# A change to a kernel

A Trainium2 kernel in raw Bass. Each change is traced through the code before it is run; then its result is given, and at the end why.

## The inputs

From the reference program:

~~~python
D_MODEL = 1024
BATCH = 1
SEQ = 256
DEPTH = 1
MEM_LEN = 256
MOBA_HEADS = D_MODEL // 128
MOBA_HEAD_DIM = 64
MOBA_WIDTH = MOBA_HEADS * MOBA_HEAD_DIM
MOBA_BLOCK = 256
MOBA_TOPK = 3
MOBA_Q_CHUNK = 32
GLA_HEADS = 4
GLA_VAL_DIM = (D_MODEL // 2) // GLA_HEADS
GLA_KEY_DIM = GLA_VAL_DIM // 2
GLA_K_WIDTH = GLA_HEADS * GLA_KEY_DIM
GLA_V_WIDTH = GLA_HEADS * GLA_VAL_DIM
GLA_GATE_RANK = 16
GLA_GATE_TEMP = 16.0
GLA_CHUNK = 64
MIX_WIDTH = MOBA_WIDTH + GLA_V_WIDTH
IN_SPLITS = (MOBA_WIDTH, MOBA_WIDTH, MOBA_WIDTH, GLA_K_WIDTH, GLA_K_WIDTH, GLA_V_WIDTH, GLA_V_WIDTH, GLA_GATE_RANK)
IN_WIDTH = 3 * MOBA_WIDTH + 2 * GLA_K_WIDTH + 2 * GLA_V_WIDTH + GLA_GATE_RANK
XATTN_HEADS = 4
XATTN_HEAD_DIM = D_MODEL // XATTN_HEADS
D_FF = 4 * D_MODEL
LN_EPS = 1e-5
RMS_EPS = 1e-6
DEEPNORM_ALPHA = (2.0 * DEPTH) ** 0.25
DEEPNORM_BETA = (8.0 * DEPTH) ** -0.25
kernel_name = "hymba_moba_gla_deepnorm_layer"
_drawn_inputs = setup_inputs
def setup_inputs(seed: int = 0) -> dict:
    key = jax.random.key(seed)
    ks = jax.random.split(key, 32)
    f32 = jnp.float32
    def nrm(k, shape, fan_in, gain=1.0):
        return jax.random.normal(k, shape, f32) * (gain * fan_in ** -0.5)
    L = DEPTH
    b = DEEPNORM_BETA
    in_gains = (1.0, 1.0, b, 1.0, 1.0, b, 1.0, 1.0)
    pieces = [nrm(ks[10 + i], (L, D_MODEL, w), D_MODEL, g) for i, (w, g) in enumerate(zip(IN_SPLITS, in_gains))]
    w_in = jnp.concatenate(pieces, axis=-1)
    xkv = jnp.concatenate([nrm(ks[20], (L, D_MODEL, D_MODEL), D_MODEL), nrm(ks[21], (L, D_MODEL, D_MODEL), D_MODEL, b)], axis=-1)
    return {
        "x": jax.random.normal(ks[0], (BATCH, SEQ, D_MODEL), f32),
        "mem": jax.random.normal(ks[1], (BATCH, MEM_LEN, D_MODEL), f32),
        "w_in": w_in,
        "w_gate_up": nrm(ks[2], (L, GLA_GATE_RANK, GLA_K_WIDTH), GLA_GATE_RANK),
        "b_gate": 0.1 * jax.random.normal(ks[3], (L, GLA_K_WIDTH), f32),
        "gla_norm_g": 1.0 + 0.02 * jax.random.normal(ks[4], (L, GLA_VAL_DIM), f32),
        "w_mix_o": nrm(ks[5], (L, MIX_WIDTH, D_MODEL), MIX_WIDTH, b),
        "ln1_g": 1.0 + 0.02 * jax.random.normal(ks[6], (L, D_MODEL), f32),
        "ln1_b": 0.02 * jax.random.normal(ks[7], (L, D_MODEL), f32),
        "w_xq": nrm(ks[8], (L, D_MODEL, D_MODEL), D_MODEL),
        "w_xkv": xkv,
        "w_xo": nrm(ks[9], (L, D_MODEL, D_MODEL), D_MODEL, b),
        "ln2_g": 1.0 + 0.02 * jax.random.normal(ks[22], (L, D_MODEL), f32),
        "ln2_b": 0.02 * jax.random.normal(ks[23], (L, D_MODEL), f32),
        "w_ff1": nrm(ks[24], (L, D_MODEL, D_FF), D_MODEL, b),
        "w_ff2": nrm(ks[25], (L, D_FF, D_MODEL), D_FF, b),
        "ln3_g": 1.0 + 0.02 * jax.random.normal(ks[26], (L, D_MODEL), f32),
        "ln3_b": 0.02 * jax.random.normal(ks[27], (L, D_MODEL), f32),
    }
def setup_inputs(seed=0):
    import zlib
    import numpy as np
    out = dict(_drawn_inputs(seed))
    spreads = {}
    factors = {'w_gate_up': 2.839,
     'b_gate': 7.089,
     'gla_norm_g': 25.296,
     'ln1_g': 2.716,
     'ln1_b': 2.861,
     'ln2_g': 7.664,
     'ln2_b': 7.863,
     'ln3_g': 7.821,
     'ln3_b': 8.73}
    for name, (base, spread) in spreads.items():
        noise = np.random.default_rng([zlib.crc32(name.encode()), seed]).standard_normal(out[name].shape)
        drawn = base * np.exp(spread * noise) if base else spread * noise
        out[name] = __import__('jax').numpy.asarray(drawn.astype(out[name].dtype))
    for name, factor in factors.items():
        out[name] = (out[name] * factor).astype(out[name].dtype)
    return out
~~~

## The kernel

This version passes the check below. Parts that the changes do not touch are left out, as marked.

~~~python
from contextlib import ExitStack
import numpy as np
import concourse.bass as bass
from concourse import mybir
D = 1024
S = 256
P = 128
HA, DA = 8, 64
HG, DK, DV = 4, 64, 128
CHUNK = 64
RANK = 16
HX, DX = 4, 256
F = 4 * D
GATE_TEMP = 16.0
LN_EPS, RMS_EPS = 1e-5, 1e-6
ALPHA = 2.0 ** 0.25
QA, KA, VA, QG, KG, VG, RG, GL = 0, 512, 1024, 1536, 1792, 2048, 2560, 3072
LEVELS = [64, 32, 16, 8, 4, 2, 1]
SLOPES = [2.0 ** (-8.0 * (h + 1) / HA) for h in range(HA)]
LN_COLS = [D, D, 768]
MASKED = -1e36
C_ID, C_DIST, C_MASK = 0, P, P + 3 * P
N_CONST = C_MASK + len(LEVELS) * P
G = 8
def shape_constants():
    c = np.zeros((P, N_CONST), np.float32)
    c[:, C_ID:C_ID + P] = np.eye(P)
    q, k = np.arange(P)[:, None], np.arange(S)[None, :]
    c[:, C_DIST:C_DIST + P] = np.where(k[:, :P] <= q, k[:, :P] - q, MASKED)
    c[:, C_DIST + P:C_DIST + 3 * P] = np.where(k <= q + P, k - q - P, MASKED)
    s, t = np.arange(P)[:, None], np.arange(P)[None, :]
    for n, w in enumerate(LEVELS):
        own = (s // (2 * w) == t // (2 * w)) & (s % (2 * w) < w) & (t % (2 * w) >= w)
        c[:, C_MASK + n * P:C_MASK + (n + 1) * P] = own
    return c
CHUNKS = [
    ("w_in", "cols", QG), ("w_in", "cols", QA), ("w_in", "cols", KA), ("w_in", "cols", VA),
    ("w_in", "cols", VG), ("w_in", "cols", RG),
    ("w_xkv", "cols", 0), ("w_xkv", "cols", 512), ("w_xkv", "cols", 1024),
    ("w_mix_o", "rows", 0), ("w_mix_o", "rows", 512),
    ("w_xkv", "cols", 1536),
    ("w_xq", "cols", 0), ("w_xq", "cols", 512),
    ("w_xo", "rows", 0), ("w_xo", "rows", 512),
]
N_FRONT = len(CHUNKS)
C_FF1_0, C_FF1_1, C_FF2_0, C_LOOP = N_FRONT, N_FRONT + 1, N_FRONT + 2, N_FRONT + 3
C_LAST = C_LOOP + 2 * (G - 2)
MEM_CHUNK = 6
def unit(chunk, half):
    return 1 + 2 * chunk + half + (chunk >= MEM_CHUNK)
MEM_UNIT = unit(MEM_CHUNK, 0) - 1
RAW = 4
POOL_UNITS = [unit(12, 1), unit(C_FF1_0, 1)]
EARLY = 3
def hi_count(u):
    return u + 1 - EARLY
def lo_count(u):
    return u + 1 - EARLY - sum(v <= u for v in POOL_UNITS)
def raw_count(u):
    return 16 * (u // RAW + (u % RAW >= EARLY))
FRONT_FILLS = (
    [("glr", 4), ("qg", 0), ("kg", 1), ("z", 5), ("qa0", 2), ("qa1", 3), ("ka0", 0), ("ka1", 1), ("va0", 2)]
# ... lines 63 to 75 left out
FILL = {}
for _name, _bank in FRONT_FILLS:
    FILL[_name] = (_bank, sum(b == _bank for b, _ in FILL.values()))
CHUNK_END = {0: "kg", 1: "qa1", 2: "ka1", 3: "va1", 4: "vg1", 5: "rg1", 6: "xk1", 7: "xk3", 8: "xv01",
             10: "mo11", 11: "xv11", 12: "xq1", 13: "xq3", 15: "xo11", C_FF1_0: "hid1"}
ROWS_END = {9: 1, 14: 2, C_FF2_0: 3}
FF_BASE = [sum(b == bank for b, _ in FILL.values()) for bank in range(8)]
def build(nc, x, xT, memT, w_in, w_gate_up, b_gate, gla_norm_g, w_mix_o, ln1_g, ln1_b, w_xq, w_xkv,
          w_xo, ln2_g, ln2_b, w_ff1, w_ff2, ln3_g, ln3_b, consts, out):
    f32, f32r, i32 = mybir.dt.float32, mybir.dt.float32r, mybir.dt.int32
    ALU, ACT, AX = mybir.AluOpType, mybir.ActivationFunctionType, mybir.AxisListType
# ... lines 87 to 89 left out
    with ctx:
        def sb(name, shape, dt=f32):
            return ctx.enter_context(nc.sbuf_tensor(name, shape, dt))
        def sem(name):
            return ctx.enter_context(nc.semaphore(name))
# ... lines 95 to 101 left out
        X = sb("X", [P, 2, D])
# ... lines 103 to 116 left out
        stats = sb("stats", [P, 3, 2, 2, 6])
        mv = sb("mv", [P, 3, 2, 2])
        vareps = sb("vareps", [P, 3, 2, 1])
        rstd = sb("rstd", [P, 3, 2, 1])
        cmax = sb("cmax", [P, 2 * HX])
        cneg = sb("cneg", [P, 2 * HX])
        csum = sb("csum", [P, 2 * HX])
        crec = sb("crec", [P, 2 * HX])
        with ExitStack() as first:
            const = first.enter_context(nc.sbuf_tensor("const", [P, N_CONST], f32))
            probs = first.enter_context(nc.sbuf_tensor("probs", [P, HA * 384], f32))
            probsT = first.enter_context(nc.sbuf_tensor("probsT", [P, HA * 384], f32))
            qk = first.enter_context(nc.sbuf_tensor("qk", [P, 2048], f32))
            values = first.enter_context(nc.sbuf_tensor("values", [P, 2048], f32))
            gla = first.enter_context(nc.sbuf_tensor("gla", [P, 2560], f32))
            att = first.enter_context(nc.sbuf_tensor("att", [P, 1536], f32))
            reset = first.enter_context(nc.sbuf_tensor("reset", [P, 512], f32))
            qkdiag = first.enter_context(nc.sbuf_tensor("qkdiag", [P, 512], f32))
# ... lines 135 to 143 left out
        def shared(name, a, b):
            return again[:, at[name] + a:at[name] + b]
# ... lines 146 to 157 left out
        memkT = probs[:, 0:2048].rearrange("p (m s) -> p m s", m=8)
        lng = probs[:, 2048:3072]
        memv = probsT[:, 0:2048].rearrange("p (t n) -> p t n", t=2)
        lnb = probsT[:, 2048:3072]
        cprobs = qk[:, :].rearrange("p (h t m) -> p h t m", h=HX, t=2)
        mem_hi_pieces = [shared("att", 0, 512), shared("att", 512, 1024), shared("att", 1024, 1536),
# ... lines 164 to 174 left out
        def level_mask(n):
            return const[:, C_MASK + n * P:C_MASK + (n + 1) * P].bitcast(i32)
        bank = [ctx.enter_context(nc.psum_tensor(f"bank{b}", [P, 512], f32)) for b in range(8)]
# ... lines 178 to 187 left out
        ln_in = [sem(f"ln_in{n}") for n in range(3)]
        out_done = sem("out_done")
        dve_link, act_link, pool_link = sem("dve_link"), sem("act_link"), sem("pool_link")
        zabs_done, softplus_done, cum_done = map(sem, ("zabs_done", "softplus_done", "cum_done"))
# ... lines 192 to 197 left out
        ssq_done, meansq_done, rms_done, glao_done = map(sem, ("ssq_done", "meansq_done", "rms_done", "glao_done"))
        var_done, rstd_done, ln_done = map(sem, ("var_done", "rstd_done", "ln_done"))
        centred, rest_done = sem("centred"), sem("rest_done")
        xT_hi = sem("xT_hi")
        cneg_done, cexp_done, cprob_done = map(sem, ("cneg_done", "cexp_done", "cprob_done"))
# ... lines 203 to 206 left out
        def wait_full(eng, name):
            b, before = FILL[name]
            eng.wait_ge(bank_full[b], before + 1)
            return bank[b]
        def freed(name):
            return bank_free[FILL[name][0]]
        def wait_out(eng, name):
            b, before = FILL[name]
            eng.wait_ge(bank_free[b], before + 1)
        def wait_lo(eng, u, piece=1):
            if u < EARLY:
                eng.wait_ge(early_lo, 2 * u + piece + 1)
            elif u in POOL_UNITS:
                eng.wait_ge(pool_lo, POOL_UNITS.index(u) + 1)
            else:
                eng.wait_ge(lo_done, lo_count(u))
        def early(act_part, w_part):
            return [act_part[:].rearrange("p a s -> p (a s)"), w_part[:, 0, 0, :], w_part[:, 0, 1, :]]
        def half_view(u):
            return raw[:, u % RAW, :]
        block = ctx.enter_context(nc.Block())
        @block.sync
        def _(sp):
            def chunk_source(c, half):
                name, kind, at = CHUNKS[c]
                w = weights[name]
                if kind == "cols":
                    return w[half * 512:(half + 1) * 512, at:at + 512].rearrange("(a p) n -> p a n", p=P)
                return w[at + half * 256:at + (half + 1) * 256, :].rearrange("(a p) n -> p a n", p=P)
            def load(u, src, tiles):
                if u >= RAW:
                    wait_lo(sp, u - RAW)
                if u == RAW:
                    sp.wait_ge(bank_full[FILL["glr"][0]], 1)
                sp.dma_start(half_view(u).rearrange("p (a n) -> p a n", a=tiles), src).then_inc(raw_in[u % RAW], 16)
            def load_chunk(c):
                for half in range(2):
                    load(unit(c, half), chunk_source(c, half), 4 if CHUNKS[c][1] == "cols" else 2)
            def load_ln(n):
                g, b = ln_rows[n]
                sp.dma_start(lng, g.partition_broadcast(P)).then_inc(ln_in[n], 16)
                sp.dma_start(lnb, b.partition_broadcast(P)).then_inc(ln_in[n], 16)
            for u in range(EARLY):
                src = xT.rearrange("(a p) s -> p a s", p=P) if u == 0 else chunk_source(0, u - 1)
                tiles = src.shape[1] // 2
                for piece in range(2):
                    sp.dma_start(raw[:, u, piece * 1024:(piece + 1) * 1024].rearrange("p (a n) -> p a n", a=tiles),
                                 src[:, piece * tiles:(piece + 1) * tiles, :]).then_inc(early_in[2 * u + piece], 16)
            load_chunk(1)
            sp.dma_start(const[:], consts).then_inc(const_in, 16)
            for c in range(2, 6):
                load_chunk(c)
            load(MEM_UNIT, memT.rearrange("(a p) s -> p a s", p=P), 8)
            load_chunk(6)
            sp.dma_start(X[:], x.rearrange("(t p) n -> p t n", p=P)).then_inc(x_in, 16)
            load_chunk(7)
            load_chunk(8)
            load_chunk(9)
            load_chunk(10)
            sp.wait_ge(bank_full[FILL["pv1"][0]], FILL["pv1"][1] + 1)
            load_ln(0)
            for c in range(11, N_FRONT):
                load_chunk(c)
            ff1_src = [w_ff1[half * 512:(half + 1) * 512, :].rearrange("(a p) n -> p a n", p=P) for half in range(2)]
            def load_ff1(u, g):
                sp.dma_start(raw[:, u % RAW, :].rearrange("p (a n) -> p a n", a=4),
                             ff1_src[u % 2][:, :, bass.ds(g * 512, 512)]).then_inc(raw_in[u % RAW], 16)
            def load_ff2(u, g):
                sp.dma_start(raw[:, u % RAW, :].rearrange("p (a n) -> p a n", a=2),
                             w_ff2[bass.ds(g * 512 + (u % 2) * 256, 256), :].rearrange("(a p) n -> p a n", p=P))\
                    .then_inc(raw_in[u % RAW], 16)
            for c, source, g in ((C_FF1_0, load_ff1, 0), (C_FF1_1, load_ff1, 1), (C_FF2_0, load_ff2, 0)):
                for half in range(2):
                    u = unit(c, half)
                    wait_lo(sp, u - RAW)
                    source(u, g)
                if c == C_FF1_0:
                    sp.wait_ge(ln_done, 4)
                    load_ln(1)
            u0 = unit(C_LOOP, 0)
            with sp.Fori(0, G // 2 - 1) as i:
                for n in range(4):
                    for half in range(2):
                        k = 2 * n + half
                        sp.wait_ge(lo_done, i * 8 + lo_count(u0 + k - RAW))
                        if n % 2 == 0:
                            load_ff1(u0 + k, i * 2 + 2 + n // 2)
                        else:
                            load_ff2(u0 + k, i * 2 + 1 + n // 2)
            for half in range(2):
                u = unit(C_LAST, half)
                wait_lo(sp, u - RAW)
                load_ff2(u, G - 1)
            sp.wait_ge(ln_done, 8)
            load_ln(2)
            for t in range(2):
                c = LN_COLS[2] // 2
                for n, cols in enumerate((slice(0, c), slice(c, 2 * c), slice(2 * c, D))):
                    if n < 2:
                        sp.wait_ge(ln_done, 8 + 2 * t + n + 1)
                    else:
                        sp.wait_ge(rest_done, t + 1)
                    sp.dma_start(out[t * P:(t + 1) * P, cols], X[:, t, cols]).then_inc(out_done, 16)
            sp.wait_ge(out_done, 96)
        @block.gpsimd
        def _(pool):
            pool.memset(minus_half[:], -0.5).then_inc(half_done, 1)
            pool.memset(headsel[:], 0.0).then_inc(pool_link, 1)
            pool.memset(reset[:], 1.0).then_inc(pool_link, 1)
            pool.wait_ge(pool_link, 2)
            pool.memset(headsel[0:64, 0:1], 1.0).then_inc(headsel_done, 1)
            pool.wait_ge(headsel_done, 1)
            pool.memset(headsel[64:128, 1:2], 1.0).then_inc(headsel_done, 1)
            pool.wait_ge(headsel_done, 2)
            pool.memset(reset[:, :].rearrange("p (c s) -> p c s", s=CHUNK)[:, :, 0:1], 0.0).then_inc(reset_done, 1)
            pool.wait_ge(const_in, 16)
            for h in range(HA):
                pool.tensor_scalar(probsT[:, h * 384:(h + 1) * 384], const[:, C_DIST:C_DIST + 384],
                                   SLOPES[h] * DA ** 0.5, None, ALU.mult).then_inc(bias_done, 1)
            wait_out(pool, "qg")
            wait_out(pool, "kg")
            pool.tensor_tensor(qkdiag[:], qgT, kgT, ALU.mult).then_inc(qkdiag_done, 1)
            pool.wait_ge(cum_done, 1)
            pool.memset(att[:, 0:1024], 0.0).then_inc(att_zeroed, 1)
            pool.memset(lev_q[0], 0.0).then_inc(lev_q_zeroed, 1)
            wait_full(pool, "diag")
            pool.memset(lev_q[1], 0.0).then_inc(lev_q_zeroed, 1)
            pool.wait_ge(lev_q_zeroed, 2)
            pool.wait_ge(small_in, 32)
            for t in range(2):
                wait_out(pool, f"rg{t}")
                v = sg[:, t, :].rearrange("p (h n) -> p h n", h=HG)
                pool.tensor_tensor(v, v, gnorm[:, :].unsqueeze(1).to_broadcast([P, HG, DV]), ALU.mult)\
                    .then_inc(gate_done, 1)
            for n in range(len(LEVELS) + 1):
                w = LEVELS[n] if n < len(LEVELS) else P
                def part(v, c):
                    return v.rearrange("p (b c w) -> p b c w", c=2, w=w)[:, :, c, :]
                pool.wait_ge(decay_done, n + 1)
                if n >= 1:
                    pool.wait_ge(lev_done, 3 * n)
                if n >= 2:
                    b, before = FILL[f"lv{n - 2}"]
                    pool.wait_ge(bank_full[b], before + 1)
                if n < 2:
                    pool.wait_ge(bank_full[FILL["score7"][0]], FILL["score7"][1] + 1)
                pool.tensor_tensor(part(lev[n % 2], 0), part(kgT, 0), part(expo[n % 2], 0), ALU.mult).then_inc(lev_done, 1)
                if n == len(LEVELS):
                    pool.tensor_tensor(part(lev[n % 2], 1), part(qgT, 1), part(expo[n % 2], 1), ALU.mult)\
                        .then_inc(lev_done, 1)
                else:
                    for r in range(2):
                        own = slice(64 * r, 64 * r + 64)
                        pool.wait_ge(lev_done, 3 * n + 1 + r)
                        q, e = (v[own, :].rearrange("p (a b c w) -> p a b c w", a=4, c=2, w=w)[:, :, :, 1, :]
                                for v in (qgT, expo[n % 2]))
                        pool.tensor_tensor(lev_q[n % 2][own, :, r, :].rearrange("p a (b w) -> p a b w", w=w), q, e,
                                           ALU.mult).then_inc(lev_done, 1)
            pool.wait_ge(half_done, 1)
            for t in range(2):
                pool.wait_ge(meansq_done, t + 1)
                pool.tensor_tensor(rms[:, 4 * t:4 * t + 4], meansq[:, 4 * t:4 * t + 4], minus_half[:, 0:4], ALU.pow)\
                    .then_inc(rms_done, 1)
            for n in range(3):
                if n == 1:
                    for k, u in enumerate(POOL_UNITS):
                        pool.wait_ge(hi_done, hi_count(u))
                        pool.tensor_tensor(w_lo[:, 0, 1, :], half_view(u), w_hi[:, 0, 1, :].bitcast(f32), ALU.subtract)\
                            .then_inc(pool_lo, 1)
                for t in range(2):
                    pool.wait_ge(var_done, 2 * n + t + 1)
                    pool.tensor_tensor(rstd[:, n, t, :], vareps[:, n, t, :], minus_half[:, 0:1], ALU.pow)\
                        .then_inc(rstd_done, 1)
                    if n == 2:
                        v, rest = X[:, t, LN_COLS[2]:], slice(LN_COLS[2], D)
                        pool.wait_ge(ln_in[2], 32)
                        pool.wait_ge(rstd_done, 5 + t)
                        pool.tensor_scalar(v, v, mv[:, n, t, 0:1], rstd[:, n, t, :], ALU.subtract, ALU.mult)\
                            .then_inc(centred, 1)
                        pool.wait_ge(centred, 2 * t + 1)
                        pool.tensor_tensor(v, v, lng[:, rest], ALU.mult).then_inc(centred, 1)
                        pool.wait_ge(centred, 2 * t + 2)
                        pool.tensor_tensor(v, v, lnb[:, rest], ALU.add).then_inc(rest_done, 1)
        @block.scalar
        def _(act):
            def hi(u, dst, chunk=None):
                act.wait_ge(raw_in[u % RAW], raw_count(u))
                if chunk is not None and chunk >= 2:
                    before = chunk - 2
                    if before in ROWS_END:
                        act.wait_ge(rows_used, ROWS_END[before])
                    elif before in CHUNK_END:
                        wait_full(act, CHUNK_END[before])
                    else:
                        act.wait_ge(bank_full[3], FF_BASE[3] + 1)
                act.copy(dst, half_view(u)).then_inc(hi_done, 1)
            def hi_half(c, half):
                hi(unit(c, half), w_hi[:, c % 2, half, :], c)
            def evacuate(name, dst, scale=None):
                b = wait_full(act, name)
                if scale is None:
                    return act.copy(dst, b[:, :]).then_inc(freed(name), 1)
                return act.mul(dst, b[:, :], scale).then_inc(freed(name), 1)
            act.dma_start(wglr[:], w_in[:, GL:GL + RANK].rearrange("(a p) n -> p a n", p=P)).then_inc(wglr_in, 16)
            act.dma_start(wgu[:], w_gate_up).then_inc(wgu_in, 16)
            act.dma_start(bgate[:], b_gate).then_inc(small_in, 16)
            act.dma_start(gnorm[:], gla_norm_g.partition_broadcast(P)).then_inc(small_in, 16)
            for u, whole in enumerate(early(actA_hi, w_hi)):
                for piece in range(2):
                    act.wait_ge(early_in[2 * u + piece], 16)
                    act.copy(whole[:, piece * 1024:(piece + 1) * 1024], raw[:, u, piece * 1024:(piece + 1) * 1024])\
                        .then_inc(early_hi, 1)
            hi_half(1, 0)
            wait_full(act, "glr")
            act.copy(glrT[:], bank[4][0:RANK, 0:S]).then_inc(freed("glr"), 1)
            hi_half(1, 1)
            evacuate("qg", qgT, DK ** -0.5)
            evacuate("kg", kgT)
            act.wait_ge(zabs_done, 1)
            act.activation(zabs, zabs, ACT.Exp, scale=-1.0).then_inc(act_link, 1)
            act.wait_ge(act_link, 1)
            act.activation(zabs, zabs, ACT.Ln, bias=1.0).then_inc(softplus_done, 1)
            for n in range(2):
                hi_half(2, n)
                evacuate(f"qa{n}", qaT[:, 2 * n:2 * n + 2, :].rearrange("p m s -> p (m s)"))
# ... lines 432 to 434 left out
            def exps(h):
                for t, (a, b) in enumerate(((0, P), (P, 3 * P))):
                    if t == 0:
                        act.wait_ge(score_done, h + 1)
                    else:
                        wait_out(act, f"score{h}")
                    v = probs[:, h * 384 + a:h * 384 + b]
                    act.activation(v, v, ACT.Exp, bias=negmax[:, 2 * h + t:2 * h + t + 1], scale=-1.0,
                                   accum_out=sums[:, 2 * h + t:2 * h + t + 1]).then_inc(exp_done, 1)
            def transposed(h):
                b = wait_full(act, f"pt{h}")
                act.copy(probsT[:, h * 384:(h + 1) * 384], b[:, 0:384]).then_inc(freed(f"pt{h}"), 1)
# ... lines 447 to 466 left out
            def exp_r(t):
                b = wait_full(act, f"rg{t}")
                act.activation(sg[:, t, :], b[:, :], ACT.Exp, scale=-1.0).then_inc(expr_done, 1)
# ... lines 470 to 474 left out
            def mix(n, name):
                b = wait_full(act, name)
                if name.startswith("pv"):
                    dst = actA_hi[:, 2 * n:2 * n + 2, :]
                else:
                    dst = actA_hi[:, 4:8, (n - 2) * P:(n - 1) * P]
                act.copy(dst, b[:, :].rearrange("p (m s) -> p m s", m=dst.shape[1])).then_inc(mix_hi, 1)
# ... lines 482 to 485 left out
            def decay(n):
                act.wait_ge(expo_done, n + 1)
                act.activation(expo[n % 2], expo[n % 2], ACT.Exp, scale=1.0 / GATE_TEMP).then_inc(decay_done, 1)
            def memk(n):
                evacuate(f"xk{n}", memkT[:, 2 * n:2 * n + 2, :].rearrange("p m s -> p (m s)"))
# ... lines 491 to 525 left out
            def piece(k, name=None):
                if name is None:
                    wait_full(act, "av1")
                    wait_out(act, "lv6")
                    src = mem_pieces[k]
                else:
                    src = wait_full(act, name)[:, :]
                act.copy(mem_hi_pieces[k], src).then_inc(mem_hi, 1)
            def xpose(n, name):
                t, c = divmod(n % 4, 2)
                b = wait_full(act, name)
                act.copy(actA_hi[:, 4 * c:4 * c + 4, t * P:(t + 1) * P],
                         b[:, :].rearrange("p (m s) -> p m s", m=4)).then_inc(xT_hi, 1)
# ... lines 539 to 548 left out
            def cq(h):
                b = wait_full(act, f"xq{h}")
                act.copy(cq_hi[:, 2 * h:2 * h + 2, :].rearrange("p m s -> p (m s)"), b[:, :]).then_inc(cq_hi_done, 1)
            def cexps(h):
                act.wait_ge(cneg_done, h + 1)
                b = wait_full(act, f"cs{h}")
                for t in range(2):
                    i = act.activation(cprobs[:, h, t, :], b[:, t * S:(t + 1) * S], ACT.Exp,
                                       bias=cneg[:, 2 * h + t:2 * h + t + 1], scale=DX ** -0.5,
                                       accum_out=csum[:, 2 * h + t:2 * h + t + 1])
                    i.then_inc(cexp_done if t == 0 else freed(f"cs{h}"), 1)
            def cT(h):
                b = wait_full(act, f"cpt{h}")
                act.copy(cprobsT_hi[:, h, :, :].rearrange("p m s -> p (m s)"), b[:, :]).then_inc(cT_hi_done, 1)
            def cross(h):
                b = wait_full(act, f"cpv{h}")
                act.copy(actB_hi[:, 2 * h:2 * h + 2, :], b[:, :].rearrange("p (m s) -> p m s", m=2)).then_inc(cross_hi, 1)
# ... lines 566 to 589 left out
            def relus(g2, f, use):
                b = 2 * g2 + f
                act.wait_ge(bank_full[b], use)
                act.activation(relu[:, f, :], bank[b][:, :], ACT.Relu).then_inc(bank_free[b], 1)
            def hid(g2, f, n):
                act.wait_ge(sq_done, n)
                act.copy(actB_hi[:, 4 * g2 + 2 * f:4 * g2 + 2 * f + 2, :],
                         relu[:, f, :].rearrange("p (m s) -> p m s", m=2)).then_inc(hid_hi, 1)
            def hi_loop(k, half, i):
                u = unit(C_LOOP + k, half)
                act.wait_ge(raw_in[u % RAW], i * 32 + raw_count(u))
                if k % 2:
                    act.wait_ge(rows_used, i * 2 + (3 + k // 2))
                else:
                    act.wait_ge(bank_full[k - 1], i + (FF_BASE[k - 1] + k // 2))
                act.copy(w_hi[:, (C_LOOP + k) % 2, half, :], raw[:, u % RAW, :]).then_inc(hi_done, 1)
            def first_relu(t):
                wait_full(act, f"hid{t}")
                act.activation(relu[:, t, :], bank[FILL[f"hid{t}"][0]][:, :], ACT.Relu).then_inc(freed(f"hid{t}"), 1)
            def first_hid(t):
                b = wait_full(act, f"ht{t}")
                act.copy(actB_hi[:, 0:4, t * P:(t + 1) * P], b[:, :].rearrange("p (m s) -> p m s", m=4))\
                    .then_inc(hid_hi, 1)
# ... lines 613 to 644 left out
        def _(dve):
            chain = [0]
            def link(ins):
                chain[0] += 1
                ins.then_inc(dve_link, 1)
                dve.wait_ge(dve_link, chain[0])
            def lo(u, dst, hi_part):
                dve.wait_ge(hi_done, hi_count(u))
                dve.tensor_tensor(dst, half_view(u), hi_part.bitcast(f32), ALU.subtract).then_inc(lo_done, 1)
            def lo_half(c, half):
                lo(unit(c, half), w_lo[:, c % 2, half, :], w_hi[:, c % 2, half, :])
            flat = "p a s -> p (a s)"
            for u, (whole, hi_part) in enumerate(zip(early(actA_lo, w_lo), early(actA_hi, w_hi))):
                for piece in range(2):
                    cut = slice(piece * 1024, (piece + 1) * 1024)
                    dve.wait_ge(early_hi, 2 * u + piece + 1)
                    dve.tensor_tensor(whole[:, cut], raw[:, u, cut], hi_part[:, cut].bitcast(f32), ALU.subtract)\
                        .then_inc(early_lo, 1)
            lo_half(1, 0)
# ... lines 664 to 666 left out
            for f in range(2):
                i = dve.tensor_scalar(zlin[:, f * S:(f + 1) * S], b[:, f * S:(f + 1) * S], bgate[:, f:f + 1], None, ALU.add)
                i.then_inc(freed("z") if f == 1 else dve_link, 1)
            chain[0] += 1
            dve.wait_ge(dve_link, chain[0])
            wait_out(dve, "z")
            dve.scalar_tensor_tensor(zabs, zlin, -1.0, zlin, ALU.mult, ALU.max).then_inc(zabs_done, 1)
            lo_half(2, 0)
            lo_half(2, 1)
            dve.wait_ge(softplus_done, 1)
            link(dve.scalar_tensor_tensor(zlin, zlin, 0.0, zabs, ALU.min, ALU.subtract))
            dve.wait_ge(reset_done, 1)
            dve.tensor_tensor_scan(cum, reset[:], zlin, 0.0, ALU.mult, ALU.add).then_inc(cum_done, 1)
            lo_half(3, 0)
            lo_half(3, 1)
            def score(h):
                b = wait_full(dve, f"score{h}")
                dve.wait_ge(bias_done, h + 1)
                for t, (a, e) in enumerate(((0, P), (P, 3 * P))):
                    i = dve.tensor_tensor_reduce(
                        out=probs[:, h * 384 + a:h * 384 + e], in0=b[:, a:e],
                        in1=probsT[:, h * 384 + a:h * 384 + e], scale=-DA ** -0.5, scalar=3e38,
                        op0=ALU.add, op1=ALU.min, accum_out=negmax[:, 2 * h + t:2 * h + t + 1])
                    i.then_inc(score_done if t == 0 else freed(f"score{h}"), 1)
            def norm(h):
                dve.wait_ge(exp_done, 2 * h + 2)
                link(dve.reciprocal(rsums[:, 2 * h:2 * h + 2], sums[:, 2 * h:2 * h + 2]))
                for t, (a, e) in enumerate(((0, P), (P, 3 * P))):
                    v = probs[:, h * 384 + a:h * 384 + e]
                    dve.tensor_scalar(v, v, rsums[:, 2 * h + t:2 * h + t + 1], None, ALU.mult).then_inc(prob_done, 1)
            lo_half(4, 0)
            for h in range(4):
# ... lines 699 to 712 left out
            def exponents(n):
                e, c4 = expo[n % 2], cum
                if n >= 2:
                    dve.wait_ge(lev_done, 3 * (n - 1))
                else:
                    dve.wait_ge(bank_full[FILL["score7"][0]], FILL["score7"][1] + 1)
                if n < len(LEVELS) and LEVELS[n] < CHUNK:
                    w = LEVELS[n]
                    ev = e.rearrange("p (b c w) -> p b c w", c=2, w=w)
                    cv = c4.rearrange("p (b c w) -> p b c w", c=2, w=w)
                    mid = cv[:, :, 0, w - 1:w].to_broadcast([P, 512 // (2 * w), w])
                    link(dve.tensor_tensor(ev[:, :, 0, :], mid, cv[:, :, 0, :], ALU.subtract))
                    dve.tensor_tensor(ev[:, :, 1, :], cv[:, :, 1, :], mid, ALU.subtract).then_inc(expo_done, 1)
                    return
                ev = e.rearrange("p (f c w) -> p f c w", f=2, c=4)
                cv = c4.rearrange("p (f c w) -> p f c w", f=2, c=4)
                def last(c):
                    return cv[:, :, c, CHUNK - 1:CHUNK].to_broadcast([P, 2, CHUNK])
                if n < len(LEVELS):
                    for c in (0, 2):
                        link(dve.tensor_tensor(ev[:, :, c, :], last(c), cv[:, :, c, :], ALU.subtract))
                    link(dve.tensor_copy(ev[:, :, 1, :], cv[:, :, 1, :]))
                    dve.tensor_copy(ev[:, :, 3, :], cv[:, :, 3, :]).then_inc(expo_done, 1)
                else:
                    link(dve.tensor_tensor(ev[:, :, 0, :], last(0), cv[:, :, 0, :], ALU.subtract))
                    link(dve.tensor_tensor(ev[:, :, 0, :], ev[:, :, 0, :], last(1), ALU.add))
                    link(dve.tensor_tensor(ev[:, :, 1, :], last(1), cv[:, :, 1, :], ALU.subtract))
                    link(dve.tensor_copy(ev[:, :, 2, :], cv[:, :, 2, :]))
                    dve.tensor_tensor(ev[:, :, 3, :], cv[:, :, 3, :], last(2), ALU.add).then_inc(expo_done, 1)
            def masked(n):
                name, w = f"lv{n}", LEVELS[n]
                b = wait_full(dve, name)
                if n == 0:
                    dve.wait_ge(att_zeroed, 1)
                else:
                    wait_out(dve, f"lv{n - 1}")
                dve.copy_predicated(
                    att[:, 0:1024].rearrange("p (a b c w) -> p a b c w", a=8, c=2, w=w)[:, :, :, 1, :],
                    level_mask(n).rearrange("p (b c w) -> p b c w", c=2, w=w)[:, :, 1, :]
                    .unsqueeze(1).to_broadcast([P, 8, 64 // w, w]),
                    b[:, :].rearrange("p (a b w) -> p a b w", a=8, w=w)).then_inc(freed(name), 1)
            def silu(t):
                dve.wait_ge(expr_done, t + 1)
                v = sg[:, t, :]
                link(dve.tensor_scalar(v, v, 1.0, None, ALU.add))
                link(dve.reciprocal(v, v))
                b = wait_full(dve, f"rg{t}")
                dve.tensor_tensor(v, v, b[:, :], ALU.mult).then_inc(freed(f"rg{t}"), 1)
            def mix(n, name):
                b = wait_full(dve, name)
                dve.wait_ge(mix_hi, n + 1)
                sl = (slice(None), slice(2 * n, 2 * n + 2), slice(None)) if n < 2 else \
                    (slice(None), slice(4, 8), slice((n - 2) * P, (n - 1) * P))
                hi_part = actA_hi[sl]
                dve.tensor_tensor(actA_lo[sl], b[:, :].rearrange("p (m s) -> p m s", m=hi_part.shape[1]),
                                  hi_part.bitcast(f32), ALU.subtract).then_inc(freed(name), 1)
            lo(MEM_UNIT, actB_lo[:].rearrange(flat), actB_hi[:].rearrange(flat))
            exponents(0)
# ... lines 771 to 798 left out
            dve.wait_ge(bank_full[b1[0]], b1[1] + 1)
            for t in range(2):
                b = bank[FILL[f"av{t}"][0]]
                for h in range(HG):
                    v = vg[:, t, h * DV:(h + 1) * DV]
                    k = 4 * t + 2 * (h // 2) + h % 2
                    i = dve.scalar_tensor_tensor(v, v, diag[:, k:k + 1], b[:, h * DV:(h + 1) * DV], ALU.mult, ALU.add)
                    i.then_inc(dve_link if h < HG - 1 else freed(f"av{t}"), 1)
                chain[0] += HG - 1
            for t in range(2):
                dve.wait_ge(ssq_done, 4 * t + 4)
                dve.wait_ge(dve_link, chain[0])
                dve.tensor_scalar(meansq[:, 4 * t:4 * t + 4], ssq[:, 4 * t:4 * t + 4], 1.0 / DV, RMS_EPS,
                                  ALU.mult, ALU.add).then_inc(meansq_done, 1)
            for t in range(2):
                dve.wait_ge(rms_done, t + 1)
                dve.wait_ge(gate_done, t + 1)
                for h in range(HG):
                    v = vg[:, t, h * DV:(h + 1) * DV]
                    dve.scalar_tensor_tensor(v, v, rms[:, 4 * t + h:4 * t + h + 1], sg[:, t, h * DV:(h + 1) * DV],
                                             ALU.mult, ALU.mult).then_inc(glao_done, 1)
            lo_half(10, 0)
            mix(2, "gt0")
            mix(3, "gt1")
            lo_half(10, 1)
            lo_half(11, 0)
            lo_half(11, 1)
            def add_half(n, t, c, banks):
                b, full, free = banks[c]
                v = X[:, t, c * 512:(c + 1) * 512]
                dve.wait_ge(full[0], full[1])
                dve.scalar_tensor_tensor(v, v, ALPHA, b[:, :], ALU.mult, ALU.add).then_inc(free, 1)
            def half_stats(n, t, c, banks):
                b, full, free = banks[c]
                dve.wait_ge(free, full[1])
                dve.bn_stats(stats[:, n, t, c, :], X[:, t, c * 512:(c + 1) * 512]).then_inc(dve_link, 1)
                chain[0] += 1
            def normalize(n, t):
                dve.wait_ge(dve_link, chain[0])
                link(dve.bn_aggr(mv[:, n, t, :], stats[:, n, t, :, :].rearrange("p c k -> p (c k)")))
                dve.tensor_scalar(vareps[:, n, t, :], mv[:, n, t, 1:2], LN_EPS, None, ALU.add).then_inc(var_done, 1)
                dve.wait_ge(ln_in[n], 32)
                cols = [slice(c * LN_COLS[n] // 2, (c + 1) * LN_COLS[n] // 2) for c in range(2)]
                for c in cols:
                    dve.scalar_tensor_tensor(X[:, t, c], X[:, t, c], mv[:, n, t, 0:1], lng[:, c],
                                             ALU.subtract, ALU.mult).then_inc(dve_link, 1)
                chain[0] += 2
                dve.wait_ge(rstd_done, 2 * n + t + 1)
                for k, c in enumerate(cols):
                    dve.wait_ge(dve_link, chain[0] - 1 + k)
                    dve.scalar_tensor_tensor(X[:, t, c], X[:, t, c], rstd[:, n, t, :], lnb[:, c],
                                             ALU.mult, ALU.add).then_inc(ln_done, 1)
            def layer_norm(n, t, banks):
                for c in range(2):
                    add_half(n, t, c, banks)
                    half_stats(n, t, c, banks)
                normalize(n, t)
            def front_banks(t, name):
                return [(bank[FILL[f"{name}{t}{c}"][0]],
                         (bank_full[FILL[f"{name}{t}{c}"][0]], FILL[f"{name}{t}{c}"][1] + 1),
                         freed(f"{name}{t}{c}")) for c in range(2)]
            def xpose(n, name):
                t, c = divmod(n % 4, 2)
                b = wait_full(dve, name)
                dve.wait_ge(xT_hi, n + 1)
                sl = (slice(None), slice(4 * c, 4 * c + 4), slice(t * P, (t + 1) * P))
                dve.tensor_tensor(actA_lo[sl], b[:, :].rearrange("p (m s) -> p m s", m=4),
                                  actA_hi[sl].bitcast(f32), ALU.subtract).then_inc(freed(name), 1)
            dve.wait_ge(x_in, 16)
            layer_norm(0, 0, front_banks(0, "mo"))
            layer_norm(0, 1, front_banks(1, "mo"))
            xpose(0, "xt00")
            xpose(1, "xt01")
            lo_half(12, 0)
            xpose(2, "xt10")
            xpose(3, "xt11")
            def piece(k, name=None):
                src = mem_pieces[k] if name is None else wait_full(dve, name)[:, :]
                dve.wait_ge(mem_hi, k + 1)
                dve.tensor_tensor(mem_lo_pieces[k], src, mem_hi_pieces[k].bitcast(f32), ALU.subtract)\
                    .then_inc(mem_lo if name is None else freed(name), 1)
            def cq(h):
                b = wait_full(dve, f"xq{h}")
                dve.wait_ge(cq_hi_done, h + 1)
                sl = (slice(None), slice(2 * h, 2 * h + 2), slice(None))
                dve.tensor_tensor(cq_lo[sl], b[:, :].rearrange("p (m s) -> p m s", m=2),
                                  cq_hi[sl].bitcast(f32), ALU.subtract).then_inc(freed(f"xq{h}"), 1)
            def cT(h):
                b = wait_full(dve, f"cpt{h}")
                dve.wait_ge(cT_hi_done, h + 1)
                dve.tensor_tensor(cprobsT_lo[:, h], b[:, :].rearrange("p (m s) -> p m s", m=2),
                                  cprobsT_hi[:, h].bitcast(f32), ALU.subtract).then_inc(freed(f"cpt{h}"), 1)
            for k in range(4):
                piece(k)
            piece(6, "xv10")
            def cmaxes(h):
                b = wait_full(dve, f"cs{h}")
                link(dve.tensor_reduce(cmax[:, 2 * h:2 * h + 2], b[:, :].rearrange("p (t m) -> p t m", t=2),
                                       AX.X, ALU.max))
                dve.tensor_scalar(cneg[:, 2 * h:2 * h + 2], cmax[:, 2 * h:2 * h + 2], -DX ** -0.5, None, ALU.mult)\
                    .then_inc(cneg_done, 1)
            def cnorm(h):
                dve.wait_ge(cexp_done, h + 1)
                wait_out(dve, f"cs{h}")
                link(dve.reciprocal(crec[:, 2 * h:2 * h + 2], csum[:, 2 * h:2 * h + 2]))
                for t in range(2):
                    v = cprobs[:, h, t, :]
                    dve.tensor_scalar(v, v, crec[:, 2 * h + t:2 * h + t + 1], None, ALU.mult).then_inc(cprob_done, 1)
            def cross(h):
                b = wait_full(dve, f"cpv{h}")
                dve.wait_ge(cross_hi, h + 1)
                dve.tensor_tensor(actB_lo[:, 2 * h:2 * h + 2, :], b[:, :].rearrange("p (m s) -> p m s", m=2),
                                  actB_hi[:, 2 * h:2 * h + 2, :].bitcast(f32), ALU.subtract)\
                    .then_inc(freed(f"cpv{h}"), 1)
            lo_half(13, 0)
# ... lines 914 to 942 left out
            def square(g2, f, n):
                dve.wait_ge(bank_free[2 * g2 + f], n)
                dve.tensor_tensor(relu[:, f, :], relu[:, f, :], relu[:, f, :], ALU.mult).then_inc(sq_done, 1)
            def hid(g2, f, n):
                dve.wait_ge(hid_hi, n)
                sl = (slice(None), slice(4 * g2 + 2 * f, 4 * g2 + 2 * f + 2), slice(None))
                dve.tensor_tensor(actB_lo[sl], relu[:, f, :].rearrange("p (m s) -> p m s", m=2),
                                  actB_hi[sl].bitcast(f32), ALU.subtract).then_inc(hid_lo, 1)
            def lo_loop(k, half, i):
                c = C_LOOP + k
                u = unit(c, half)
                dve.wait_ge(hi_done, i * 8 + hi_count(u))
                dve.tensor_tensor(w_lo[:, c % 2, half, :], raw[:, u % RAW, :], w_hi[:, c % 2, half, :].bitcast(f32),
                                  ALU.subtract).then_inc(lo_done, 1)
            def first_square(t):
                wait_out(dve, f"hid{t}")
                dve.tensor_tensor(relu[:, t, :], relu[:, t, :], relu[:, t, :], ALU.mult).then_inc(sq_done, 1)
            def first_hid(t):
                b = wait_full(dve, f"ht{t}")
                dve.wait_ge(hid_hi, t + 1)
                dve.tensor_tensor(actB_lo[:, 0:4, t * P:(t + 1) * P], b[:, :].rearrange("p (m s) -> p m s", m=4),
                                  actB_hi[:, 0:4, t * P:(t + 1) * P].bitcast(f32), ALU.subtract)\
                    .then_inc(freed(f"ht{t}"), 1)
            layer_norm(1, 0, front_banks(0, "xo"))
# ... lines 967 to 1004 left out
        def _(pe):
            def begin(name):
                b, before = FILL[name]
                if before:
                    pe.wait_ge(bank_free[b], before)
                return bank[b]
            def full(name):
                return bank_full[FILL[name][0]]
            def three(dst, stat, mov, start, stop):
                pe.matmul(dst, stat[0], mov[0], start=start, stop=False)
                pe.matmul(dst, stat[0], mov[1], start=False, stop=False)
                return pe.matmul(dst, stat[1], mov[0], start=False, stop=stop)
            def weight(c, k, a, b):
                return [w[:, c % 2, k // 4, (k % 4) * 512 + a:(k % 4) * 512 + b] for w in (w_hi, w_lo)]
            def weight_rows(c, k, a, b):
                return [w[:, c % 2, k // 2, (k % 2) * 1024 + a:(k % 2) * 1024 + b] for w in (w_hi, w_lo)]
            A, B = (actA_hi, actA_lo), (actB_hi, actB_lo)
            def features(c, step, src, name, ready=None):
                b = begin(name)
                for m in range(2):
                    for k in range(8):
                        if step == 0 and m == 0 and k % 4 == 0:
                            wait_lo(pe, unit(c, k // 4))
                            if ready is not None:
                                ready(k // 4)
                        i = three(b[:, m * S:(m + 1) * S], weight(c, k, (2 * step + m) * P, (2 * step + m + 1) * P),
                                  [a[:, k, :] for a in src], k == 0, k == 7)
                i.then_inc(full(name), 1)
            def tokens(c, t, src, name, between={}):
                b = begin(name)
                for k in range(8):
                    if t == 0 and k % 4 == 0:
                        wait_lo(pe, unit(c, k // 4))
                    if k in between:
                        between[k]()
                    i = three(b[:, :], [a[:, k, t * P:(t + 1) * P] for a in src], weight(c, k, 0, 512), k == 0, k == 7)
                i.then_inc(full(name), 1)
# ... lines 1042 to 1088 left out
            def score(h):
                b = begin(f"score{h}")
                r = slice(64 * (h % 2), 64 * (h % 2) + 64)
                pe.matmul(b[:, 0:P], qaT[r, h // 2, 0:P], kaT[r, h // 2, 0:P], start=True, stop=True)
                pe.matmul(b[:, P:3 * P], qaT[r, h // 2, P:S], kaT[r, h // 2, :], start=True, stop=True)\
                    .then_inc(full(f"score{h}"), 1)
            def transpose_probs(h):
                b = begin(f"pt{h}")
                pe.wait_ge(prob_done, 2 * h + 2)
                for a in range(3):
                    i = pe.transpose(b[:, a * P:(a + 1) * P], probs[:, h * 384 + a * P:h * 384 + (a + 1) * P], ident)
                i.then_inc(full(f"pt{h}"), 1)
# ... lines 1101 to 1137 left out
            def level(n):
                pe.wait_ge(lev_done, 3 * n + 3)
                b = begin(f"lv{n}")
                for a in range(4):
                    t, f = divmod(a, 2)
                    i = pe.matmul(b[:, a * P:(a + 1) * P], lev[n % 2][:, f * S + t * P:f * S + (t + 1) * P],
                                  lev_q[n % 2][:, 2 * f + t, :, :], start=True, stop=True)
                i.then_inc(full(f"lv{n}"), 1)
# ... lines 1146 to 1180 left out
            def transpose_gla():
                for t in range(2):
                    b = begin(f"gt{t}")
                    pe.wait_ge(glao_done, 4 * t + 4)
                    for h in range(HG):
                        i = pe.transpose(b[:, h * P:(h + 1) * P], vg[:, t, h * DV:(h + 1) * DV], ident)
                    i.then_inc(full(f"gt{t}"), 1)
# ... lines 1188 to 1191 left out
            def transpose_x(n, t, name, halves=(0, 1)):
                for c in halves:
                    b = begin(f"{name}{t}{c}")
                    pe.wait_ge(ln_done, 4 * n + 2 * t + c + 1)
                    for m in range(4):
                        i = pe.transpose(b[:, m * P:(m + 1) * P], X[:, t, (4 * c + m) * P:(4 * c + m + 1) * P], ident)
                    i.then_inc(full(f"{name}{t}{c}"), 1)
# ... lines 1199 to 1201 left out
            def keys(h):
                return [v.rearrange("p (m s) -> p m s", m=2) for v in (mem_hi_pieces[h], mem_lo_pieces[h])]
            def cscore(h):
                b = begin(f"cs{h}")
                wait_out(pe, f"xq{h}")
                for t in range(2):
                    for d in range(2):
                        i = three(b[:, t * S:(t + 1) * S],
                                  [q[:, 2 * h + d, t * P:(t + 1) * P] for q in (cq_hi, cq_lo)],
                                  [k[:, d, :] for k in keys(h)], d == 0, d == 1)
                i.then_inc(full(f"cs{h}"), 1)
            def ctranspose(h):
                b = begin(f"cpt{h}")
                pe.wait_ge(cprob_done, 2 * h + 2)
                for m in range(2):
                    for t in range(2):
                        i = pe.transpose(b[:, m * S + t * P:m * S + (t + 1) * P], cprobs[:, h, t, m * P:(m + 1) * P], ident)
                i.then_inc(full(f"cpt{h}"), 1)
            def cvalues(h):
                b = begin(f"cpv{h}")
                wait_out(pe, f"cpt{h}")
                for d in range(2):
                    for m in range(2):
                        k, at = 4 + 2 * (h // 2) + m, h % 2 * DX + d * P
                        i = three(b[:, d * S:(d + 1) * S],
                                  [v[:, at:at + P] for v in (mem_hi_pieces[k], mem_lo_pieces[k])],
                                  [p[:, h, m, :] for p in (cprobsT_hi, cprobsT_lo)], m == 0, m == 1)
                i.then_inc(full(f"cpv{h}"), 1)
            def normed(name):
                return lambda c: [wait_out(pe, f"{name}{t}{c}") for t in range(2)]
# ... lines 1232 to 1249 left out
            def heads_2_3():
                cvalues(2)
                ctranspose(3)
# ... lines 1253 to 1264 left out
            def transpose_hidden():
                for t in range(2):
                    b = begin(f"ht{t}")
                    pe.wait_ge(sq_done, t + 1)
                    for m in range(4):
                        i = pe.transpose(b[:, m * P:(m + 1) * P], relu[:, t, m * P:(m + 1) * P], ident)
                    i.then_inc(full(f"ht{t}"), 1)
# ... lines 1272 to 1303 left out
            def need(c):
                return [lo_count(unit(c, half)) for half in range(2)]
# ... lines 1306 to 1314 left out
def kernel(**inputs):
# ... lines 1316 to 1325 left out
    args = {n: nc.dram_tensor(f"in_{n}", arrays[f"in_{n}"].shape, mybir.dt.float32, kind="ExternalInput").ap()
            for n in names + ["consts"]}
    out = nc.dram_tensor("out", (S, D), mybir.dt.float32, kind="ExternalOutput").ap()
# ... lines 1329 to 1332 left out
~~~

## The check

Each version is built for the chip and then run in the instruction-level simulator with its race detector on. The run must end, and the outputs must be finite and agree with the reference within bounds. A version can fail by a data race, a semaphore race, a deadlock, NaN or inf, wrong values, a read of memory that it has not written, or a refusal by the build. The simulator fills memory that was never written with NaN and refuses most reads of bytes that still belong to an earlier tile. The race detector takes semaphore waits and drains, with what follows from them, as order. Queue order serves between TensorE's matmuls and transposes, except in the row-tile case below; on another engine it does not order a compute instruction's write after an earlier compute instruction's read, whatever the distance. It also counts as data races, when nothing orders them, two engines on one PSUM bank and 32-partition quadrant, reads included; two matmuls from different row tiles of one tiling mode into one bank and quadrant; and two Pool instructions in which different Q7 cores both read or both write the same 16 partitions, the cores being counted from each operand's start partition. A wait on an engine's compute instruction covers its earlier compute instructions. Most reads of SBUF or PSUM bytes last written under another tensor's name are refused, padding included.

## Change 1, to the kernel above

~~~diff
--- before.py
+++ after.py
@@ -17,7 +17,7 @@
 QA, KA, VA, QG, KG, VG, RG, GL = 0, 512, 1024, 1536, 1792, 2048, 2560, 3072
 LEVELS = [64, 32, 16, 8, 4, 2, 1]
 SLOPES = [2.0 ** (-8.0 * (h + 1) / HA) for h in range(HA)]
-LN_COLS = [D, D, 768]
+LN_COLS = [D, D, 704]
 MASKED = -1e36
 C_ID, C_DIST, C_MASK = 0, P, P + 3 * P
 N_CONST = C_MASK + len(LEVELS) * P
@@ -380,13 +380,12 @@
                     if n == 2:
                         v, rest = X[:, t, LN_COLS[2]:], slice(LN_COLS[2], D)
                         pool.wait_ge(ln_in[2], 32)
+                        pool.scalar_tensor_tensor(v, v, mv[:, n, t, 0:1], lng[:, rest], ALU.subtract, ALU.mult)\
+                            .then_inc(centred, 1)
+                        pool.wait_ge(centred, t + 1)
                         pool.wait_ge(rstd_done, 5 + t)
-                        pool.tensor_scalar(v, v, mv[:, n, t, 0:1], rstd[:, n, t, :], ALU.subtract, ALU.mult)\
-                            .then_inc(centred, 1)
-                        pool.wait_ge(centred, 2 * t + 1)
-                        pool.tensor_tensor(v, v, lng[:, rest], ALU.mult).then_inc(centred, 1)
-                        pool.wait_ge(centred, 2 * t + 2)
-                        pool.tensor_tensor(v, v, lnb[:, rest], ALU.add).then_inc(rest_done, 1)
+                        pool.scalar_tensor_tensor(v, v, rstd[:, n, t, :], lnb[:, rest], ALU.mult, ALU.add)\
+                            .then_inc(rest_done, 1)
         @block.scalar
         def _(act):
             def hi(u, dst, chunk=None):
~~~

### Trace

1. The diff, hunk by hunk.
   - `LN_COLS = [D, D, 704]`: the third layer norm's split moves from column 768 to 704. It touches `X`, `lng` and `lnb` slices and the output DMA column slices.
   - Pool, `n == 2`: three instructions become two `scalar_tensor_tensor`. The first reads `X`, `mv` and `lng`, the second `X`, `rstd` and `lnb`. `centred` is raised once per `t` instead of twice, with its wait now `t + 1`. The `rstd_done` wait moves below the first instruction.

2. Do the columns still tile 0 to 1024? In `normalize(2, t)` the slices are `c * 704 // 2`, giving 0:352 and 352:704. Pool takes `X[:, t, 704:]` with `rest = slice(704, 1024)`, so each operand is 320 wide. SP computes `c = 704 // 2 = 352` and stores 0:352, 352:704 and 704:1024. There are no gaps or overlaps. SP still issues 2 × 3 DMAs, and 6 × 16 = 96 matches `sp.wait_ge(out_done, 96)`. For n = 0 and 1 the entry is still D, so those norms are untouched.

3. Could Pool overwrite `X` columns 704:1024 while VectorE still needs them? `add_half` writes 512:1024, and `half_stats` reads them into `stats` with a `dve_link` increment. `normalize` waits `dve_link` at `chain[0]`, then runs `link(dve.bn_aggr(...))`, then `vareps` with `var_done`. Pool's `pool.wait_ge(var_done, 2 * n + t + 1)` is 5 for t = 0 and 6 for t = 1, so that chain covers the add, the statistics read and `mv`. After it, VectorE touches only 0:704 of that row block.

4. `mv` used to be read after the `rstd_done` wait and is now read before it. Is it complete? The `link` around `bn_aggr` waits for its completion before `vareps` issues, and `var_done` follows. Pool waited on that earlier in the same loop body, so the moved wait takes nothing from `mv`.

5. `lng` and `lnb`: SP runs `sp.wait_ge(ln_done, 8)` and then `load_ln(2)`, raising `ln_in[2]` to 32. Pool's `pool.wait_ge(ln_in[2], 32)` stays ahead of the first read and covers both rows. The views are the same names as before, sliced 704:1024 inside 1024 columns. No later load rewrites them.

6. `rstd`: Pool itself writes `rstd[:, 2, t, :]` and raises `rstd_done`. The counts are 5 at t = 0 and 6 at t = 1. `pool.wait_ge(rstd_done, 5 + t)` precedes the only instruction that now reads it.

7. `centred`: at t = 0 the first instruction takes it to 1 and the wait is 1. At t = 1 it goes to 2 and the wait is 2. All increments come from Pool in sequence, and no other printed line waits on it. The second instruction reads and writes `v` after that wait, so the in-place rewrite is ordered. The Trainium skill's GPSIMD page warns that Pool instructions need a wait where another core wrote the partitions; here every operand starts at partition 0 and the wait exists anyway.

8. `rest_done` is raised by the last instruction to 1, then 2, and SP waits `t + 1` before storing 704:1024. The first two slices wait `ln_done` 9, 10 and then 11, 12, and `normalize` still raises it twice per `t`. No store can start before its columns are final.

9. Values: the new form is ((x − mean) · g) · rstd + b. The old one is ((x − mean) · rstd) · g + b. The difference is rounding only, and VectorE's half already uses the new form.

10. Is `scalar_tensor_tensor` legal on Pool? All operands are SBUF float32, with `[P, 1]` scalars and a 128 × 320 shape, so PSUM is not involved. Printed Pool code has only `memset`, `tensor_scalar` and `tensor_tensor`; the three-operand form is printed on VectorE alone. The Trainium skill does not say whether Pool's dispatcher takes it. That the earlier code spent three instructions where two would serve is a hint of a limit, but no printed rule refuses it. This remains the one open point.

11. Weighing: ordering, counts, columns and arithmetic close. The riskiest new access is the earlier read of `mv` and `X`, closed by `pool.wait_ge(var_done, 2 * n + t + 1)`. A build refusal of the new Pool instruction is the only remaining way to fail, possible but not shown. The forecast is a pass, with moderate confidence.

Verdict before the run: it passes the check (chance of passing: 58 in 100).

### Result

The version was refused by the build.

~~~text
ValueError: I-361: Engine Pool is invalid for TensorScalarPtr instruction. Must be DVE. A scalar_tensor_tensor runs only on the Vector engine (DVE), and the compiler refuses the program. Use nc.vector.scalar_tensor_tensor
  line 1328, in kernel: build(nc, out=out, **args)
  line 311, in build: @block.gpsimd
  line 383, in _: pool.scalar_tensor_tensor(v, v, mv[:, n, t, 0:1], lng[:, rest], ALU.subtract, ALU.mult)\
~~~

## Why change 1 failed

Another version passed the same check. Against the failing version (the hunks that bear on the fault; 3 others are left out):

~~~diff
--- before.py
+++ after.py
@@ -377,15 +378,16 @@
                     pool.wait_ge(var_done, 2 * n + t + 1)
                     pool.tensor_tensor(rstd[:, n, t, :], vareps[:, n, t, :], minus_half[:, 0:1], ALU.pow)\
                         .then_inc(rstd_done, 1)
-                    if n == 2:
-                        v, rest = X[:, t, LN_COLS[2]:], slice(LN_COLS[2], D)
+                    if n == 2 and t == 0:
+                        v, rest = X[:, t, LN3_COLS:], slice(LN3_COLS, D)
                         pool.wait_ge(ln_in[2], 32)
-                        pool.scalar_tensor_tensor(v, v, mv[:, n, t, 0:1], lng[:, rest], ALU.subtract, ALU.mult)\
+                        pool.wait_ge(rstd_done, 5)
+                        pool.tensor_scalar(v, v, mv[:, n, t, 0:1], rstd[:, n, t, :], ALU.subtract, ALU.mult)\
                             .then_inc(centred, 1)
-                        pool.wait_ge(centred, t + 1)
-                        pool.wait_ge(rstd_done, 5 + t)
-                        pool.scalar_tensor_tensor(v, v, rstd[:, n, t, :], lnb[:, rest], ALU.mult, ALU.add)\
-                            .then_inc(rest_done, 1)
+                        pool.wait_ge(centred, 1)
+                        pool.tensor_tensor(v, v, lng[:, rest], ALU.mult).then_inc(centred, 1)
+                        pool.wait_ge(centred, 2)
+                        pool.tensor_tensor(v, v, lnb[:, rest], ALU.add).then_inc(rest_done, 1)
         @block.scalar
         def _(act):
             def hi(u, dst, chunk=None):
~~~

The diff moves a fused operation onto the Pool queue: `pool.scalar_tensor_tensor(v, v, mv[:, n, t, 0:1], lng[:, rest], ALU.subtract, ALU.mult)`. The build stops on this line, at the first `n == 2` pass of the `@block.gpsimd` body: "Engine Pool is invalid for TensorScalarPtr instruction. Must be DVE."

The deciding rule comes from the message: a `scalar_tensor_tensor` runs only on the Vector engine. Operand memory, shape, semaphores and column ranges play no part in the refusal.

The second new line, `pool.scalar_tensor_tensor(v, v, rstd[:, n, t, :], lnb[:, rest], ALU.mult, ALU.add)`, breaks the same rule. The build stopped before it, so its own refusal is likely but not run.

The kernel before the change did this work on Pool with one `pool.tensor_scalar` and two `pool.tensor_tensor`, and kept `scalar_tensor_tensor` on VectorE, as in `normalize`. The repair returns to those three instructions, with `centred` waits 1 and 2 and `pool.wait_ge(rstd_done, 5)` ahead of the first. No Pool `scalar_tensor_tensor` remains, so the fault is cured, not silenced.

On a chip. The build refuses this version, so no program exists and nothing reaches a chip.

The trace in hindsight. Step 10 reached the right place and weighed it wrongly. It noted that "the three-operand form is printed on VectorE alone", called the earlier three instructions "a hint of a limit", and then let "no printed rule refuses it" carry the forecast. Step 11 called a refusal "possible but not shown" and put the earlier read of `mv` and `X` forward as the riskiest access.

Legality of the operation on the engine was left as an open point, and the forecast of a pass leaned on legal operands: float32 in SBUF with `[P, 1]` scalars. The printed code leaned the other way. Every `scalar_tensor_tensor` in it is a `dve` call, among them `zabs`, `add_half` and `normalize`. The Pool block spelled out the same arithmetic in three instructions with two `centred` waits between them.

Steps 2 to 9 count 352 and 704 for the slices, 96 for `out_done`, 1 and 2 for `centred`, 5 and 6 for `rstd_done`. Step 6 calls Pool's second instruction the only one that reads `rstd`; that holds on Pool alone, since `normalize` on VectorE reads `rstd[:, n, t, :]` too, behind its own `rstd_done` wait. None of these steps bears on the refusal.

To carry over. When a change puts an instruction kind on an engine that the passing code never gives it, check that engine's legality for the instruction itself, apart from its operands. `scalar_tensor_tensor` is refused on Pool and accepted only on the Vector engine.
